# A change to a kernel

A Trainium2 kernel in raw Bass. Each change is traced through the code before it is run; then its result is given, and at the end why.

## The inputs

From the reference program:

~~~python
D_MODEL = 1024
BATCH = 1
SEQ = 1024
DEPTH = 1
CHUNK = 64
HEAD_DIM = 64
A_HEADS = 8
A_KV_HEADS = 2
A_GROUP = A_HEADS // A_KV_HEADS
A_WINDOW = 128
A_WIN_CHUNKS = A_WINDOW // CHUNK
REL_BUCKETS = 32
REL_MAX_DIST = 128
B_HEADS = 4
B_KEY_DIM = 64
B_VAL_DIM = 64
C_HEADS = 4
C_HEAD_DIM = 64
C_GROUPS = 2
C_STATE = 64
C_CONV = 4
D_HEADS = 4
D_QBLOCK = 128
N_BRANCH = 4
A_Q_W = A_HEADS * HEAD_DIM
A_KV_W = A_KV_HEADS * HEAD_DIM
B_K_W = B_HEADS * B_KEY_DIM
B_V_W = B_HEADS * B_VAL_DIM
C_INNER = C_HEADS * C_HEAD_DIM
C_BC_W = C_GROUPS * C_STATE
C_CONV_DIM = C_INNER + 2 * C_BC_W
D_W = D_HEADS * HEAD_DIM
IN_SPLITS = (A_Q_W, A_KV_W, A_KV_W, B_K_W, B_K_W, B_V_W, B_V_W, C_INNER, C_CONV_DIM, C_HEADS, D_W, D_W, D_W, D_HEADS, N_BRANCH * D_MODEL)
D_IN = sum(IN_SPLITS)
N_EXPERTS = 64
N_EXPERT_GROUPS = 8
TOPK_GROUPS = 4
TOP_K = 6
EXPERT_FF = 256
SHARED_FF = 256
ROUTED_SCALE = 2.5
MOE_BLOCK = 128
MOE_BLOCKS_PER_STEP = 8
DEEPNORM_ALPHA = (2.0 * DEPTH) ** 0.25
~~~

The reference program's inputs, by name, type and shape:

~~~text
x: float32 [1, 1024, 1024]
ln_in_g: float32 [1024]
ln_in_b: float32 [1024]
w_in: float32 [1, 1024, 7432]
a_sinks: float32 [1, 8]
rel_bias: float32 [32, 8]
b_lower_bounds: float32 [1, 256]
b_norm_w: float32 [1, 256]
c_conv_w: float32 [1, 4, 512]
c_conv_b: float32 [1, 512]
c_dt_bias: float32 [1, 4]
c_a_log: float32 [1, 4]
c_d_skip: float32 [1, 4]
c_norm_w: float32 [1, 256]
d_f_bias: float32 [1, 4]
w_br_a: float32 [1, 512, 1024]
w_br_b: float32 [1, 256, 1024]
w_br_c: float32 [1, 256, 1024]
w_br_d: float32 [1, 256, 1024]
w_out: float32 [1, 1024, 1024]
ln1_g: float32 [1, 1024]
ln1_b: float32 [1, 1024]
w_router: float32 [1, 1024, 64]
router_bias: float32 [1, 64]
w_exp_gate: float32 [1, 64, 1024, 256]
w_exp_up: float32 [1, 64, 1024, 256]
w_exp_down: float32 [1, 64, 256, 1024]
w_sh_gate: float32 [1, 1024, 256]
w_sh_up: float32 [1, 1024, 256]
w_sh_down: float32 [1, 256, 1024]
ln2_g: float32 [1, 1024]
ln2_b: float32 [1, 1024]
~~~

## The kernel

This version passes the check below. Parts that the changes do not touch are left out, as marked.

~~~python
from contextlib import ExitStack
import numpy as np
import concourse.bass as bass
from concourse import mybir
F32 = mybir.dt.float32
BF16 = mybir.dt.bfloat16
U32 = mybir.dt.uint32
I32 = mybir.dt.int32
ALU = mybir.AluOpType
ACT = mybir.ActivationFunctionType
AX = mybir.AxisListType
P = 128
D = 1024
T = 1024
KT = D // P
NT = T // P
HALF = 512
HD = 64
# ... lines 19 to 22 left out
NE, TOPK, GROUPS, TOPG = 64, 6, 8, 4
# ... lines 24 to 30 left out
SPILLED = GATES_A + GATES_B + GATES_C + GATES_D
# ... lines 32 to 39 left out
R2 = R1 + 8192
R3 = R2 + 8192
WK = R3 + 6400
ARENA = WK + 5400
# ... lines 44 to 48 left out
def bcast(ap, shape):
    return ap.to_broadcast(shape)
def setup(nc, ctx, ins):
    g = Shared()
    g.nc, g.ctx, g.ins = nc, ctx, ins
    def sb(name, shape, dt=F32):
        return ctx.enter_context(nc.sbuf_tensor(name, shape, dt))
# ... lines 56 to 58 left out
    def sem(name):
        stage_sems.append(keep(name))
        return stage_sems[-1]
# ... lines 62 to 65 left out
    g.sb, g.sem, g.keep, g.release = sb, sem, keep, release
    g.arena = sb("arena", [P, ARENA])
    def region(at, *dims):
        n = int(np.prod(dims))
        assert at + n <= ARENA
        names = "abcd"[:len(dims)]
        ap = g.arena[:, at:at + n]
        if len(dims) == 1:
            return ap
        kw = {c: d for c, d in zip(names, dims)}
        return ap.rearrange(f"p ({' '.join(names)}) -> p {' '.join(names)}", **kw)
    g.region = region
    g.bank = ctx.enter_context(nc.psum_tensor("banks", [P, 8, HALF], F32))
    g.hT = region(HT0, KT, T)
    g.yT = region(YT0, 10, T)
    g.wslot = [region(W0 + i * SLOT, KT, 256) for i in range(2)]
    g.qA = region(R1, A_PAIRS, T)
    g.kA = region(R1 + 4096, 2, HD + T)
    g.vA = region(R1 + 4096 + 2 * (HD + T), NT, P)
    g.qB = region(R2, 2, T)
    g.fB = region(R2 + 2048, 2, T)
    g.igB = region(R2 + 4096, NT, 512)
    g.cX = region(R3, 4, T + 3)
    g.zC = region(R3 + 4 * (T + 3), NT, 256)
    g.qD = region(R1, 2, T)
# ... lines 91 to 98 stand in the diff
    g.dskip = sb("dskip", [P, 4])
    g.rowbias, g.rowlog = sb("rowbias", [8, 1]), sb("rowlog", [8, 1])
    g.lbB = sb("lbB", [P, 2])
    g.normB, g.normC = sb("normB", [P, 2]), sb("normC", [P, 2])
    g.convw, g.convb = sb("convw", [P, 4, 4]), sb("convb", [P, 4])
    g.relb, g.onehot = sb("relb", [32, A_HEADS]), region(YT0 + 9 * T, 256)[0:32]
    g.index, g.list, g.flag = sb("index", [P, 4, 2], U32), sb("list", [P, 4, 3]), sb("flag", [P, 2])
    g.row_to = sb("row_to", [P, 2], U32)
    g.relwide = region(WK + 3584, A_HEADS, P)[0:32]
    g.const_ready, g.params = keep("const_ready"), keep("params")
# ... lines 109 to 111 left out
def plan_slots(g):
    w = g.ins["w_in"][0].rearrange("(k p) n -> p k n", p=P)
    S = []
    def slot(pieces, units):
        S.append(Slot(pieces=[(at, w[:, :, c:c + n]) for at, c, n in pieces], units=units))
# ... lines 117 to 128 left out
    slot([(0, CDT, 4), (4, DF, 4)], fm(lambda act, h, bank: [(g.rows[:, h * HALF:(h + 1) * HALF], bank)], 0, 8))
# ... lines 130 to 144 left out
    g.S = S
    g.slots_a = len(S)
    gate_slots(g, 0, GATES_A)
    g.slots_b = len(S)
    slot(whole(DQ), fm(plain(g.qD[:, 0, :])) + fm(plain(g.qD[:, 1, :]), P))
    slot(whole(DK), fm(halves(g.kD[:, 0], 0)) + fm(halves(g.kD[:, 1], 0), P))
    slot(whole(DV), tm(wide(g.vD, 0), 0, 256, 2))
    gate_slots(g, GATES_A, GATES_A + GATES_B)
    g.slots_c = len(S)
    gate_slots(g, GATES_A + GATES_B, GATES_A + GATES_B + GATES_C)
    g.slots_d = len(S)
    gate_slots(g, GATES_A + GATES_B + GATES_C, SPILLED)
    g.slots_merge = len(S)
    gate_slots(g, SPILLED, KT // 2 * 4)
    g.U = [(n, u) for n, s in enumerate(S) for u in s.units]
    g.first_unit = [sum(len(s.units) for s in S[:n]) for n in range(len(S) + 1)]
# ... lines 161 to 164 left out
def gate_slots(g, first, last):
    w = g.ins["w_in"][0].rearrange("(k p) n -> p k n", p=P)
    for q in range(first, last):
        jj, b = divmod(q, 4)
        c = GATE + b * D + jj * 256
        g.S.append(Slot(pieces=[(0, w[:, :, c:c + 256])],
# ... lines 171 to 174 left out
    for at, src in g.S[n].pieces:
# ... lines 176 to 184 left out
    n, (kind, col, width, at, _) = g.U[u]
# ... lines 186 to 189 left out
    w, bank = g.wslot[n % 2], proj_bank(g, u, banks)
    if kind == "fm":
        mm = pe.matmul(bank[0:width], w[:, q, col:col + width], g.hT[:, q, at * HALF:(at + 1) * HALF],
                       start=(q == 0), stop=(q == KT - 1))
# ... lines 194 to 203 left out
    n, (kind, col, width, at, place) = g.U[u]
    act.wait_ge(g.proj_ready, u + 1)
    bank = proj_bank(g, u, banks)
# ... lines 207 to 209 left out
def filler(g, pe, first_slot, last_slot):
    parts = [(u, q) for u in range(g.first_unit[first_slot], g.first_unit[last_slot]) for q in range(KT)]
    def fill(n=None):
        n = len(parts) if n is None else n
        for u, q in parts[:n]:
            project_part(g, pe, u, q, (6, 7))
        del parts[:n]
# ... lines 217 to 223 left out
def stager(g, act, first_slot, last_slot, staging):
    units = list(range(g.first_unit[first_slot], g.first_unit[last_slot]))
    done = [0]
    def stage(n=None):
        n = len(units) if n is None else min(n, len(units))
        for u in units[done[0]:n]:
            stage_gate(g, act, u, staging)
        done[0] = max(done[0], n)
    return stage
# ... lines 233 to 241 left out
def norm_in(g):
    nc, sem, bank = g.nc, g.sem, g.bank
    x = g.region(YT0, NT, D)
    stats, mv = g.sb("stats0", [P, NT, 2, 6]), g.sb("mv0", [P, NT, 2])
    rstd = g.sb("rstd0", [P, NT])
    relval = g.region(WK + A_HEADS * WIN, A_HEADS, 256)
    skew = nc.dram_tensor("skew", [P * A_HEADS * 256], F32, kind="Internal").ap()
    g.biasA = g.region(WK, A_HEADS, WIN)
    stat_done, mean_done, var_eps, std_done, rstd_done = map(sem, (
        "stat_done", "mean_done", "var_eps", "std_done", "rstd_done"))
    x_in = [sem(f"x_in{m}") for m in range(NT)]
    x_normed, xT_ready, xT_read = sem("x_normed"), sem("xT_ready"), [sem("xT_read0"), sem("xT_read1")]
    zeroed, rel_wide, rel_ready, rel_read, rel_stored, bias_in = map(sem, (
        "zeroed", "rel_wide", "rel_ready", "rel_read", "rel_stored", "bias_in"))
    xt = g.ins["x"][0].rearrange("(m p) d -> m p d", p=P)
    with nc.Block() as block:
# ... lines 258 to 283 left out
            sp.dma_start(skew.rearrange("(p n) -> p n", p=P),
                         relval.rearrange("p a b -> p (a b)")).then_inc(rel_stored, 16)
            sp.wait_ge(rel_stored, 16)
            wide = A_HEADS * 256
            view = bass.AP(tensor=skew.tensor, offset=63, ap=[[wide - 1, P], [256, A_HEADS], [1, WIN]])
            sp.dma_start(g.biasA, view).then_inc(bias_in, 16)
            sp.wait_ge(bias_in, 16)
        @block.gpsimd
        def _(pool):
# ... lines 293 to 299 stand in the diff
                               pattern=[[1, P]], channel_multiplier=-1).then_inc(g.const_ready, 1)
            pool.affine_select(out=g.neg_above[:], in_=g.neg_above[:], compare_op=ALU.is_ge, fill=NEG, base=0,
                               pattern=[[-1, P]], channel_multiplier=1).then_inc(g.const_ready, 1)
        @block.scalar
        def _(act):
            def turned(h):
                for k in range(0, KT, 2):
                    i = h * KT + k
                    act.wait_ge(xT_ready, i + 1)
# ... lines 309 to 322 left out
        def _(dve):
# ... lines 324 to 352 left out
            dve.tensor_copy(g.relwide, bcast(g.relb[:].unsqueeze(2), [32, A_HEADS, P])).then_inc(rel_wide, 1)
            turned(0)
            normalize(1)
            turned(1)
        @block.tensor
        def _(pe):
            def bias_rows():
                pe.wait_ge(rel_wide, 1)
                for h in range(A_HEADS):
                    mm = pe.matmul(bank[:, 4 + h // 2, (h % 2) * 256:(h % 2 + 1) * 256],
# ... lines 363 to 369 stand in the diff
                pe.wait_ge(x_normed, 4 * (h + 1))
                for k in range(KT):
                    i = h * KT + k
                    if i >= 4:
                        pe.wait_ge(xT_read[i % 2], (i - 4) // 2 + 1)
                    for m in range(4):
                        mm = pe.transpose(bank[:, i % 4, m * P:(m + 1) * P],
                                          x[:, 4 * h + m, k * P:(k + 1) * P], g.ident[:])
                    mm.then_inc(xT_ready, 1)
def project(g):
# ... lines 380 to 382 left out
    zero_pad = g.sem("zero_pad")
    with g.nc.Block() as block:
        @block.sync
        def _(sp):
            for n in range(2, g.slots_a + 2):
                load_slot(g, sp, n)
        @block.gpsimd
        def _(pool):
            pool.memset(g.kA[:, :, 0:HD], 0.0).then_inc(zero_pad, 1)
            pool.memset(g.cX[:, :, 0:3], 0.0).then_inc(zero_pad, 1)
            pool.wait_ge(zero_pad, 2)
            pool.memset(g.kA[HD:P, 0, HD:], 0.0).then_inc(zero_pad, 1)
            pool.wait_ge(zero_pad, 3)
            pool.memset(g.kA[0:HD, 1, HD:], 0.0).then_inc(zero_pad, 1)
        @block.tensor
        def _(pe):
            for u in range(n_units):
                project_unit(g, pe, u, banks)
        @block.scalar
        def _(act):
            for u in range(n_units):
                read_unit(g, act, u, banks)
def mix_a(g):
    nc, sem, bank = g.nc, g.sem, g.bank
    probs = [g.region(WK + 1536 + 512 * i, 2, 256) for i in range(2)]
    probsT = [g.region(WK + 2560 + 512 * i, 2, 2, P) for i in range(2)]
    y = g.region(WK + 3584, A_HEADS * HD)
    maxA, negA = g.sb("maxA", [P, NT, 2, 4]), g.sb("negA", [P, NT, 2, 4])
    sumA, sinkA = g.sb("sumA", [P, NT, 2, 4]), g.sb("sinkA", [P, NT, 2, 4])
    N = NT * 4
    staging = g.region(WK + 4864, HALF)
    (scores, rowmax, negmax, probs_done, pT_ready, pT_read, pv_done, sink_gap, sink_exp, den_done, rden,
     y_done, yT_ready, yT_read, masked) = [sem("a_" + n) for n in (
         "scores", "rowmax", "negmax", "probs", "pT_ready", "pT_read", "pv", "sink_gap", "sink_exp", "den",
# ... lines 417 to 419 left out
    def read_yT(act, m):
        act.wait_ge(yT_ready, m + 1)
        act.activation(g.yT[:, 0:4, m * P:(m + 1) * P], bank[:, 4 + m % 2, :].rearrange("p (c n) -> p c n", c=4),
                       ACT.Copy).then_inc(yT_read, 1)
    with nc.Block() as block:
        @block.sync
        def _(sp):
            spill_gates(g, sp, g.slots_a, g.slots_b, staging)
        @block.gpsimd
        def _(pool):
            for b in range(2):
                pool.memset(probs[b], 0.0).then_inc(masked, 1)
            pool.wait_ge(masked, 2)
            pool.memset(g.biasA[0:HD, :, P:WIN], 8 * NEG).then_inc(masked, 1)
            pool.wait_ge(masked, 3)
            pool.memset(g.biasA[HD:P, :, 0:HD], 8 * NEG).then_inc(masked, 1)
        @block.tensor
        def _(pe):
# ... lines 438 to 470 left out
            fill = filler(g, pe, g.slots_a, g.slots_b)
# ... lines 472 to 532 left out
        def _(act):
            stage = stager(g, act, g.slots_a, g.slots_b, staging)
# ... lines 535 to 552 left out
def mix_b(g):
    nc, sem, bank = g.nc, g.sem, g.bank
    N = 2 * NT
# ... lines 556 to 558 left out
    at = WK + 2048
# ... lines 560 to 571 left out
    zeroed = g.sem("zero_kd")
    (lb0, lb1, lb2, lb3, sig, gate, keyed, floored, logged, scanned, cleared, gap, gap_min, gap_exp, kf, qg, qg_min,
     qg_exp, qz_done, expb_done, qdec_done, klast, kdec_done, att_ready, att_read, att_cut, kT_ready, kT_read, o_ready,
     o_read, u_ready, st_done, gt, silu1, silu2, sqd, ssd, sse, ssq, ssr, n1, n2, yT_ready, yT_read) = [
        sem("b_" + n) for n in (
# ... lines 577 to 590 left out
    def cut(pool, u):
        pool.wait_ge(att_read, u + 1)
        pool.affine_select(out=att[u % 2], in_=att[u % 2], compare_op=ALU.is_ge, fill=0.0, base=0,
                           pattern=[[0, 2], [1, P]], channel_multiplier=-1).then_inc(att_cut, 1)
    with nc.Block() as block:
        @block.sync
        def _(sp):
            spill_gates(g, sp, g.slots_b, g.slots_c, staging)
        @block.gpsimd
        def _(pool):
            pool.memset(g.kD[HD:P, :, 0, :], 0.0).then_inc(zeroed, 1)
            pool.wait_ge(zeroed, 1)
            pool.memset(g.kD[0:HD, :, 1, :], 0.0).then_inc(zeroed, 1)
            pool.wait_ge(zeroed, 2)
# ... lines 605 to 610 left out
            for u in range(N):
# ... lines 612 to 616 left out
                pool.tensor_tensor(gapsb[u % 2], bcast(mids(j, m).unsqueeze(2), [P, NSUB, P]),
                                   bcast(b.unsqueeze(1), [P, NSUB, P]), ALU.subtract).then_inc(gap, 1)
# ... lines 619 to 622 left out
        def _(act):
# ... lines 624 to 663 left out
            act.wait_ge(kdec_done, N)
# ... lines 665 to 676 left out
        def _(dve):
# ... lines 678 to 701 left out
            for u in range(N):
# ... lines 703 to 707 left out
                dve.tensor_tensor(qgap, b.rearrange("p (i s) -> p i s", i=NSUB),
                                  bcast(mids(j, m).unsqueeze(2), [P, NSUB, SUB]), ALU.subtract).then_inc(qg, 1)
# ... lines 710 to 714 left out
                dve.tensor_tensor(gapsb[k], gapsb[k], bcast(kk.unsqueeze(1), [P, NSUB, P]), ALU.mult).then_inc(kf, 1)
# ... lines 716 to 736 left out
            dve.wait_ge(kf, N)
# ... lines 738 to 753 left out
            for m in range(NT):
                o = o_all[:, m, :].rearrange("p (h n) -> p h n", h=4)
                dve.tensor_tensor(o, o, bcast(ss[:, m, :].unsqueeze(2), [P, 4, HD]), ALU.mult).then_inc(n1, 1)
        @block.tensor
        def _(pe):
            fill = filler(g, pe, g.slots_b, g.slots_c)
# ... lines 760 to 772 left out
            def turn_key(u):
# ... lines 774 to 776 left out
                pe.transpose(bank[:, 2, 0:P], kdec, g.ident[:]).then_inc(kT_ready, 1)
            def outputs(u):
# ... lines 779 to 785 left out
                pe.matmul(out, qdec, state[:, j].rearrange("p h n -> p (h n)"), start=True, stop=True,
                          skip_group_check=True)
# ... lines 788 to 817 left out
def mix_c(g):
    nc, sem, bank = g.nc, g.sem, g.bank
# ... lines 820 to 823 left out
    at = WK
# ... lines 825 to 835 left out
    sel, sel2 = g.region(at + 4096, 4, P)[0:8], g.region(at + 4608, 2, P)[0:8]
# ... lines 837 to 842 left out
    s = {n: sem("c_" + n) for n in names}
# ... lines 844 to 848 left out
    with nc.Block() as block:
        @block.sync
        def _(sp):
            spill_gates(g, sp, g.slots_c, g.slots_d, staging)
        @block.gpsimd
        def _(pool):
            pool.memset(keep, 1.0).then_inc(s["keepd"], 1)
            pool.wait_ge(s["keepd"], 1)
            pool.memset(keep[0:4, 0:T:P], 0.0).then_inc(s["keepd"], 1)
            pool.memset(state, 0.0).then_inc(s["clear"], 1)
            pool.wait_ge(s["silu"], 3)
            pool.wait_ge(s["clear"], 1)
            pool.memset(cz, 0.0).then_inc(s["clear"], 1)
            for m in range(NT):
                pool.wait_ge(s["tmr"], m + 1)
                if m:
                    pool.wait_ge(s["yr"], m)
                pool.tensor_tensor(skip.rearrange("p (h n) -> p h n", h=4),
                                   tm[:, 0:256].rearrange("p (h n) -> p h n", h=4),
                                   bcast(g.dskip[:].unsqueeze(2), [P, 4, HD]), ALU.mult).then_inc(s["skip"], 1)
        @block.scalar
        def _(act):
            stage = stager(g, act, g.slots_c, g.slots_d, staging)
            act.activation(neglog[:], g.rowlog[:], ACT.Exp).then_inc(s["nl"], 1)
            act.wait_ge(s["z1"], 1)
            act.activation(ab, g.rows[:], ACT.Abs).then_inc(s["z2"], 1)
# ... lines 875 to 913 left out
            for m in range(NT):
                act.wait_ge(s["yT"], m + 1)
# ... lines 916 to 918 left out
                ins.then_inc(s["yTr"], 1)
            stage()
        @block.vector
        def _(dve):
# ... lines 923 to 926 left out
            dve.tensor_scalar(g.rows[:], g.rows[:], g.rowbias[:], neg_row, ALU.add, ALU.mult).then_inc(s["z1"], 1)
# ... lines 928 to 939 left out
            dve.tensor_copy(sel, bcast(g.ident[0:8, 0:4].unsqueeze(2), [8, 4, P])).then_inc(s["sel"], 1)
            dve.tensor_copy(sel2[:, :, 0:HD], bcast(g.ident[0:8, 0:2].unsqueeze(2), [8, 2, HD])).then_inc(s["sel"], 1)
            dve.tensor_copy(sel2[:, :, HD:P], bcast(g.ident[0:8, 2:4].unsqueeze(2), [8, 2, HD])).then_inc(s["sel"], 1)
# ... lines 943 to 961 left out
            for m in range(NT):
# ... lines 963 to 966 left out
                dve.tensor_tensor(xdt.rearrange("p (h n) -> p h n", h=4),
                                  tm[:, 0:256].rearrange("p (h n) -> p h n", h=4),
                                  bcast(cols[:, m, 0, 0:4].unsqueeze(2), [P, 4, HD]), ALU.mult).then_inc(s["xdt"], 1)
                dve.wait_ge(s["E"], 4 * (m + 1))
                dve.wait_ge(s["CB"], m + 1)
                dve.tensor_tensor(att.rearrange("p (a r) n -> p a r n", a=2),
                                  E.rearrange("p (a r) n -> p a r n", a=2),
                                  bcast(bank[:, 3, 0:256].rearrange("p (a n) -> p a n", a=2).unsqueeze(2),
                                        [P, 2, 2, P]), ALU.mult).then_inc(s["att"], 1)
                dve.wait_ge(s["eb"], m + 1)
                dve.tensor_tensor(cdec, eb, bcast(tile(xc[:, 3, :], m).unsqueeze(1), [P, 2, P]),
# ... lines 978 to 981 left out
                dve.tensor_tensor(xdec.rearrange("p (h n) -> p h n", h=4), xdt.rearrange("p (h n) -> p h n", h=4),
                                  bcast(E[:, :, P - 1:P], [P, 4, HD]), ALU.mult).then_inc(s["xdec"], 1)
# ... lines 984 to 1010 left out
            for m in range(NT):
                o = o_all[:, m, :].rearrange("p (h n) -> p h n", h=2)
                dve.tensor_tensor(o, o, bcast(ss[:, m, :].unsqueeze(2), [P, 2, P]), ALU.mult).then_inc(s["n1"], 1)
        @block.tensor
        def _(pe):
            fill = filler(g, pe, g.slots_c, g.slots_d)
            fill(22)
            pe.wait_ge(s["summed"], 1)
            for m in range(NT):
                pe.transpose(bank[:, 5, 16 * m:16 * m + 8], tile(sp_rows, m), g.ident[0:8, 0:8])
                mm = pe.transpose(bank[:, 5, 16 * m + 8:16 * m + 16], tile(dec_rows, m), g.ident[0:8, 0:8])
            mm.then_inc(s["colsT"], 1)
            fill(14)
            pe.wait_ge(s["sel"], 3)
            pe.wait_ge(s["colsr"], 2)
            pe.wait_ge(s["silu"], 4)
            pe.wait_ge(s["cpad"], 2)
            for m in range(NT):
                if m:
                    pe.wait_ge(s["tmr"], m)
                for i in range(3):
                    mm = pe.transpose(bank[:, 0, i * P:(i + 1) * P], tile(xc[:, i, :], m), g.ident[:])
# ... lines 1033 to 1039 stand in the diff
                                   start=False, stop=True, skip_group_check=True)
                mm.then_inc(s["rowsb"], 1)
                if m:
                    pe.wait_ge(s["eb"], m)
                for r in range(2):
                    mm = pe.matmul(bank[:, 2, r * P:(r + 1) * P], sel2[:, r, :], tile(dec_rows, m),
                                   start=True, stop=True)
                mm.then_inc(s["eb0"], 1)
                fill(2)
# ... lines 1049 to 1052 left out
                fill(3)
# ... lines 1054 to 1060 left out
                for r in range(2):
                    pe.matmul(y[:, r::2, :], cdec[:, r, :], state[:, r::2, :],
                              start=(r == 0), stop=True, skip_group_check=True)
                pe.wait_ge(s["att"], m + 1)
                pe.wait_ge(s["xdt"], m + 1)
                for h in range(4):
                    mm = pe.matmul(y[:, h, :], att[:, h, :], xdt[:, h * HD:(h + 1) * HD],
                                   start=False, stop=True, skip_group_check=True)
                mm.then_inc(s["y"], 1)
                fill(3)
                pe.wait_ge(s["xdec"], m + 1)
                pe.matmul(bank[:, 5, 0:256], tm[:, 256:384], xdec, start=True, stop=True).then_inc(s["u"], 1)
            fill(16)
            for m in range(NT):
                pe.wait_ge(s["n1"], m + 1)
                if m >= 2:
                    pe.wait_ge(s["yTr"], m - 1)
                for j in range(2):
                    mm = pe.transpose(bank[:, m % 2, j * P:(j + 1) * P], o_all[:, m, j * P:(j + 1) * P], g.ident[:])
                mm.then_inc(s["yT"], 1)
            fill()
def mix_d(g):
    nc, sem, bank = g.nc, g.sem, g.bank
    N = 4 * NT
# ... lines 1085 to 1095 stand in the diff
    staging = g.region(WK + 4864, HALF)
# ... lines 1097 to 1107 stand in the diff
                    pe.wait_ge(s["P"], u - 1)
                    pe.wait_ge(s["mx"], u - 1)
# ... lines 1110 to 1121 stand in the diff
                pe.wait_ge(s["P"], u + 1)
                if h == 2 and i:
                    pe.wait_ge(s["yTr"], i)
                for c, tiles in enumerate(groups(i)):
                    if c:
                        fill(2)
                    n = first_turn[u] + c
                    if n:
                        pe.wait_ge(s["pTr"], n)
                    for kt in tiles:
                        mm = pe.transpose(bank[:, 4, (kt % 4) * P:(kt % 4 + 1) * P],
                                          probs[u % 2][:, kt * P:(kt + 1) * P], g.ident[:])
                    mm.then_inc(s["pT"], 1)
            def values(u):
                i, h = divmod(u, 4)
                pe.wait_ge(s["pTr"], first_turn[u + 1])
# ... lines 1138 to 1142 left out
                mm.then_inc(s["pv"], 1)
            def turn_y(i):
                pe.wait_ge(s["y"], i + 1)
                pe.wait_ge(s["pTr"], first_turn[min(4 * i + 6, N)])
                for c in range(2):
                    mm = pe.transpose(bank[:, 4, c * P:(c + 1) * P], y[:, c * P:(c + 1) * P], g.ident[:])
                mm.then_inc(s["yT"], 1)
            for i in range(N + 2):
                if i < N:
                    score(i)
# ... lines 1153 to 1159 stand in the diff
                        turn_y((i - 2) // 4 - 1)
            turn_y(NT - 1)
# ... lines 1162 to 1169 stand in the diff
                flat = bank[:, 2 * (u % 2):2 * (u % 2) + 2, :].rearrange("p b n -> p (b n)")
                dve.tensor_reduce(mx[:, i, h:h + 1], flat[:, 0:(i + 1) * P], AX.X, ALU.max).then_inc(s["mx"], 1)
                dve.wait_ge(s["mx"], u + 1)
                dve.tensor_scalar(neg[:, i, h:h + 1], mx[:, i, h:h + 1], -0.125, None, ALU.mult).then_inc(s["neg"], 1)
            def turned(u):
                i, h = divmod(u, 4)
                if u >= 2:
                    dve.wait_ge(s["pv"], u - 1)
                for c, tiles in enumerate(groups(i)):
                    dve.wait_ge(s["pT"], first_turn[u] + c + 1)
                    dve.tensor_copy(probsT[u % 2][:, tiles.start:tiles.stop, :].rearrange("p a n -> p (a n)"),
                                    bank[:, 4, 0:len(tiles) * P]).then_inc(s["pTr"], 1)
            def norm(i):
                dve.wait_ge(s["P"], 4 * i + 4)
                dve.reciprocal(den[:, i], den[:, i]).then_inc(s["rd"], 1)
                dve.wait_ge(s["rd"], i + 1)
                dve.wait_ge(s["pv"], 4 * i + 4)
                if i:
                    dve.wait_ge(s["yT"], i)
                dve.tensor_tensor(y.rearrange("p (h n) -> p h n", h=4),
                                  bank[:, 5, 0:256].rearrange("p (h n) -> p h n", h=4),
                                  bcast(den[:, i].unsqueeze(2), [P, 4, HD]), ALU.mult).then_inc(s["y"], 1)
            for i in range(N + 2):
                if i < N:
                    maxes(i)
                if 1 <= i < N + 1:
# ... lines 1196 to 1199 left out
        def _(act):
            def read_yT(i):
                act.wait_ge(s["yT"], i + 1)
                act.activation(g.yT[:, 8:10, i * P:(i + 1) * P],
                               bank[:, 4, 0:256].rearrange("p (c n) -> p c n", c=2), ACT.Copy).then_inc(s["yTr"], 1)
            stage = stager(g, act, g.slots_d, g.slots_merge, staging)
            for u in range(N):
                i, h = divmod(u, 4)
                act.wait_ge(s["neg"], u + 1)
                if u >= 2:
                    act.wait_ge(s["pT"], first_turn[u - 1])
# ... lines 1211 to 1217 stand in the diff
            stage()
WBR = R1
MERGED = WBR + 10 * D
WOUT = MERGED + KT * T
def merge(g):
    nc, sem, bank = g.nc, g.sem, g.bank
    banks = (6, 7)
    N, S = len(g.gate_unit), 4 * SPILLED
    order = sorted(range(N), key=lambda v: (v + 0.5) / S if v < S else (v - S) / (N - S))
# ... lines 1227 to 1230 left out
    s = {n: sem("m_" + n) for n in "wbr br sig prod sum".split()}
    gate_in = [sem(f"gate_in{i}") for i in range(3)]
# ... lines 1233 to 1239 left out
    with nc.Block() as block:
        @block.sync
        def _(sp):
            for a, w in zip(tiles, (g.ins["w_br_a"], g.ins["w_br_b"], g.ins["w_br_c"], g.ins["w_br_d"])):
                sp.dma_start(wbr[:, a.start:a.stop, :], w[0].rearrange("(k p) n -> p k n", p=P)).then_inc(s["wbr"], 16)
            for p, v in enumerate(order):
                if p == 3:
                    sp.dma_start(g.region(WOUT, KT, D),
                                 g.ins["w_out"][0].rearrange("(k p) n -> p k n", p=P)).then_inc(wout_in, 16)
                if v < S:
                    if p >= 3:
                        sp.wait_ge(s["sum"], p - 2)
                    sp.dma_start(sig[p % 3], g.gates[v]).then_inc(gate_in[p % 3], 16)
                elif v % 4 == 3:
                    n = g.U[g.gate_unit[v]][0]
                    if n + 2 < len(g.S):
                        load_slot(g, sp, n + 2)
        @block.tensor
        def _(pe):
            ahead = [v for v in order if v >= S][:2]
            for v in ahead:
                project_unit(g, pe, g.gate_unit[v], banks)
            for p, v in enumerate(order):
                j, b, h = place(v)
                if v >= S and v not in ahead:
                    project_unit(g, pe, g.gate_unit[v], banks)
                if p == 0:
                    pe.wait_ge(s["wbr"], 64)
                if p >= 2:
                    pe.wait_ge(s["prod"], p - 1)
                for k in tiles[b]:
                    mm = pe.matmul(bank[:, 4 + p % 2, :], wbr[:, k, j * P:(j + 1) * P],
                                   g.yT[:, k, h * HALF:(h + 1) * HALF],
                                   start=(k == tiles[b][0]), stop=(k == tiles[b][-1]))
                mm.then_inc(s["br"], 1)
        @block.scalar
        def _(act):
            for p, v in enumerate(order):
                if v < S:
                    back[p % 3] += 1
                    act.wait_ge(gate_in[p % 3], 16 * back[p % 3])
                    act.activation(sig[p % 3], sig[p % 3], ACT.Sigmoid).then_inc(s["sig"], 1)
                else:
                    u = g.gate_unit[v]
                    act.wait_ge(g.proj_ready, u + 1)
                    if p >= 3:
                        act.wait_ge(s["sum"], p - 2)
                    act.activation(sig[p % 3], proj_bank(g, u, banks), ACT.Sigmoid).then_inc(g.proj_read, 1)
        @block.vector
        def _(dve):
            read = 0
            for p, v in enumerate(order):
                if v < S:
                    read += 1
                    dve.wait_ge(s["sig"], read)
                else:
                    dve.wait_ge(g.proj_read, g.gate_unit[v] + 1)
                dve.wait_ge(s["br"], p + 1)
                dve.tensor_tensor(sig[p % 3], sig[p % 3], bank[:, 4 + p % 2, :], ALU.mult).then_inc(s["prod"], 1)
        @block.gpsimd
        def _(pool):
            for p, v in enumerate(order):
                j, b, h = place(v)
                pool.wait_ge(s["prod"], p + 1)
                dst = merged[:, j, h * HALF:(h + 1) * HALF]
                if b == 0:
                    pool.tensor_copy(dst, sig[p % 3]).then_inc(s["sum"], 1)
                else:
                    pool.wait_ge(s["sum"], p)
                    pool.tensor_tensor(dst, dst, sig[p % 3], ALU.add).then_inc(s["sum"], 1)
BASE = YT0
SHARED = R1
LISTS = 47104
def out_norm(g):
    nc, sem, bank = g.nc, g.sem, g.bank
# ... lines 1315 to 1322 left out
    base = g.region(BASE, NT, D)
    g.base = base
    at = WOUT + KT * D
# ... lines 1326 to 1331 left out
    sel, rbias, iota64 = take(NE), take(NE), take(NE)
# ... lines 1333 to 1340 left out
    s = {n: sem("o_" + n) for n in (
        "w scaled mix st ag ve sd rs xn b T0 Tr lg lgr gu si hid hT hTr dn base iota chain").split()}
    flat2 = lambda a: bank[:, a:a + 2, :].rearrange("p b n -> p (b n)")
    with nc.Block() as block:
        @block.sync
        def _(sp):
            def row(a):
                return a.rearrange("(a n) -> a n", a=1).to_broadcast([P, D])
            loads = [(wgu[:, :, 0:FF], g.ins["w_sh_gate"][0].rearrange("(k p) n -> p k n", p=P)),
                     (wgu[:, :, FF:], g.ins["w_sh_up"][0].rearrange("(k p) n -> p k n", p=P)),
                     (wdn, g.ins["w_sh_down"][0].rearrange("(k p) n -> p k n", p=P)),
                     (wr, g.ins["w_router"][0].rearrange("(k p) n -> p k n", p=P)),
                     (g1, row(g.ins["ln1_g"][0])), (b1, row(g.ins["ln1_b"][0]))]
            for dst, src in loads:
                sp.dma_start(dst, src).then_inc(s["w"], 16)
            sp.dma_start(rbias, g.ins["router_bias"][0].rearrange("(a n) -> a n", a=1).to_broadcast([P, NE])
                         ).then_inc(s["w"], 16)
            for m in range(NT):
                sp.wait_ge(s["b"], m + 1)
                sp.dma_start(g.h1_rows[m * P:(m + 1) * P, :], h1[m % 2]).then_inc(g.h1_stored[m % 2], 16)
        @block.tensor
        def _(pe):
# ... lines 1363 to 1406 left out
            def down(m):
                pe.wait_ge(s["hTr"], m + 1)
                if m:
                    pe.wait_ge(s["base"], m)
# ... lines 1411 to 1428 left out
        def _(dve):
            dve.tensor_scalar(scaled, g.ident[:], ALPHA, None, ALU.mult).then_inc(s["scaled"], 1)
            dve.wait_ge(s["w"], 112)
            def norm(m):
# ... lines 1433 to 1442 left out
                if m >= 2:
                    sum_base(m - 2)
                    dve.wait_ge(s["T0"], m - 1)
                    dve.wait_ge(s["base"], m - 1)
# ... lines 1447 to 1452 left out
            def sum_base(m):
                dve.wait_ge(s["dn"], m + 1)
                dve.scalar_tensor_tensor(out=base[:, m, :], in0=h1[m % 2], scalar=ALPHA, in1=flat2(6),
                                         op0=ALU.mult, op1=ALU.add).then_inc(s["base"], 1)
# ... lines 1457 to 1501 left out
        def _(pool):
            pool.iota(iota64, pattern=[[1, NE]], base=0, channel_multiplier=0,
                      allow_small_or_imprecise_dtypes=True).then_inc(s["iota"], 1)
            pool.iota(iota8, pattern=[[1, GROUPS]], base=0, channel_multiplier=0,
                      allow_small_or_imprecise_dtypes=True).then_inc(s["iota"], 1)
# ... lines 1507 to 1533 left out
def route(g):
    nc, sem, bank = g.nc, g.sem, g.bank
    at = 0
# ... lines 1537 to 1548 left out
    before, ones = take(P), take(P)
# ... lines 1550 to 1557 left out
    s = {n: sem("r_" + n) for n in "k0 k1 sc ch cnt fin".split()}
    step = [0]
    g.exp_in = [g.keep(f"exp_in{i}") for i in range(4)]
    with nc.Block() as block:
        @block.sync
        def _(sp):
            for e in range(3):
                load_expert(g, sp, e)
        @block.gpsimd
        def _(pool):
# ... lines 1568 to 1573 left out
            pool.memset(ones, 1.0).then_inc(s["k0"], 1)
# ... lines 1575 to 1578 left out
            pool.affine_select(out=before, in_=before, compare_op=ALU.is_gt, fill=0.0, base=0,
                               pattern=[[1, P]], channel_multiplier=-1).then_inc(s["k1"], 1)
# ... lines 1581 to 1585 left out
        def _(act):
            act.activation(chosen, g.chosen, ACT.Copy).then_inc(s["ch"], 1)
            act.activation(scores, g.scores, ACT.Copy).then_inc(s["sc"], 1)
        @block.tensor
        def _(pe):
            pe.wait_ge(s["k1"], 1)
            pe.wait_ge(s["ch"], 1)
            for m in range(NT):
                mm = pe.matmul(bank[:, 0, m * NE:(m + 1) * NE], before, chosen[:, m, :],
                               start=True, stop=(m == 0))
                for a in range(m):
                    mm = pe.matmul(bank[:, 0, m * NE:(m + 1) * NE], ones, chosen[:, a, :],
                                   start=False, stop=(a == m - 1))
            for m in range(NT):
                mm = pe.matmul(bank[:, 1, 0:NE], ones, chosen[:, m, :], start=(m == 0), stop=(m == NT - 1))
            mm.then_inc(s["cnt"], 1)
# ... lines 1602 to 1639 left out
def overflow_tables(g, dve, part, then):
    ovhot = g.region(R1, 48, NE)
    over, ovend, ones, iota48 = g.over, g.ovend, g.ones64, g.iota48
# ... lines 1643 to 1661 left out
def load_expert(g, sp, e, slot=None, sems=None):
# ... lines 1663 to 1669 left out
def experts(g):
    nc, sem, bank = g.nc, g.sem, g.bank
# ... lines 1672 to 1674 left out
    s = {n: sem("e_" + n) for n in names}
    gathered, stored = [sem(f"gathered{k}") for k in range(4)], [sem("stored0"), sem("stored1")]
# ... lines 1677 to 1699 left out
        def _(sp):
            def load(i, c):
                sp.wait_ge(s["down"], val(i, c) + 1)
                load_expert(g, sp, val(i, c) + 4, c)
            sp.wait_ge(gathered[2], 16)
            load_expert(g, sp, 3)
            with sp.Fori(0, NE // 4 - 1) as i:
                for c in range(4):
                    load(i, c)
# ... lines 1709 to 1870 left out
    at = [0]
# ... lines 1872 to 1916 left out
        mm = pe.transpose(g.bank[:, k // 4, (k % 4) * P:(k % 4 + 1) * P], cols[:, k, :], g.ident[:])
    return mm
def up_products(g, pe, xT, slot):
    wgu, _ = expert_weights(g, slot)
    for k in range(KT):
        mm = pe.matmul(g.bank[:, 2, :], xT[:, k, :], wgu[:, k, :], start=(k == 0), stop=(k == KT - 1))
# ... lines 1923 to 1926 left out
        mm = pe.transpose(g.bank[:, 3, k * P:(k + 1) * P], cols[:, k, :], g.ident[:])
    return mm
def down_products(g, pe, hidT, slot):
    _, wdn = expert_weights(g, slot)
# ... lines 1931 to 1935 left out
def overflow(g):
    nc, sem, bank = g.nc, g.sem, g.bank
    w = expert_work(g)
    names = "places q lst list flag idx turned xTa xTb up silu hid hT hTr down ya yb to gathered stored free".split()
    s = {n: sem("v_" + n) for n in names}
    places = g.region(LISTS, P)
    loaded = [sem("v_loaded")]
# ... lines 1943 to 1949 left out
        def _(sp):
            def body(o, e):
                sp.wait_ge(s["down"], o + 1)
                load_expert(g, sp, e, 0, loaded)
            blocks(sp, body)
# ... lines 1955 to 1998 left out
        def _(act):
            def body(o, e):
                act.wait_ge(s["turned"], o + 1)
                act.activation(w.xT[:, 0:4, :].rearrange("p k n -> p (k n)"), bank[:, 0, :],
                               ACT.Copy).then_inc(s["xTa"], 1)
                act.wait_ge(s["up"], o + 1)
                act.activation(w.silu, bank[:, 2, 0:FF], ACT.Silu).then_inc(s["silu"], 1)
                act.wait_ge(s["hT"], o + 1)
                act.activation(w.hidT.rearrange("p k n -> p (k n)"), bank[:, 3, 0:FF], ACT.Copy).then_inc(s["hTr"], 1)
                act.wait_ge(s["down"], o + 2)
                act.activation(w.y[0][:, 0:HALF], bank[:, 4, :], ACT.Copy, scale=w.list[:, 0, 2:3]).then_inc(s["ya"], 1)
            blocks(act, body, False)
        @block.gpsimd
        def _(pool):
            w.bounds = g.bounds
            def body(o, e):
                pool.wait_ge(s["idx"], o + 1)
                gather_rows(g, pool, w, 0, 0).then_inc(s["gathered"], 16)
                pool.wait_ge(s["ya"], o + 1)
                pool.wait_ge(s["yb"], o + 1)
                pool.wait_ge(s["to"], o + 1)
                scatter_rows(g, pool, w, 0).then_inc(s["stored"], 16)
                pool.wait_ge(s["stored"], (o + 1) * 16)
                pool.sem_inc(s["free"], 1)
            pool.sem_inc(s["free"], 1)
            blocks(pool, body, False)
def finish(g):
    nc, sem, bank = g.nc, g.sem, g.bank
    rows = [g.region(YT0 + 8192 + TOPK * D * i, TOPK, D) for i in range(3)]
    g2, b2 = g.region(0, D), g.region(D, D)
    res = [g.region(2 * D + D * i, D) for i in range(2)]
    base = g.base
    stats, mv, rstd = g.stats, g.mv, g.rstd
    names = "gb four five a d st ag ve sd rs xn g2 b2".split()
    s = {n: sem("f_" + n) for n in names}
    four_in = [sem(f"four_in{i}") for i in range(3)]
    two_in = [sem(f"two_in{i}") for i in range(3)]
    out_done = [sem("out_done0"), sem("out_done1")]
# ... lines 2037 to 2040 left out
    with nc.Block() as block:
        @block.sync
        def _(sp):
            for dst, src in ((g2, g.ins["ln2_g"][0]), (b2, g.ins["ln2_b"][0])):
                sp.dma_start(dst, src.rearrange("(a n) -> a n", a=1).to_broadcast([P, D])).then_inc(s["gb"], 16)
            for m in range(NT):
                if m >= 3:
                    sp.wait_ge(s["d"], m - 2)
                    sp.wait_ge(s["four"], m - 2)
                sp.dma_start(rows[m % 3][:, 0:4, :], y[m][:, 0:4, :]).then_inc(four_in[m % 3], 16)
                sp.dma_start(rows[m % 3][:, 4:, :], y[m][:, 4:, :]).then_inc(two_in[m % 3], 16)
        @block.tensor
        def _(pe):
            for m in range(NT):
                pe.wait_ge(four_in[m % 3], 16 * (m // 3 + 1))
                if m >= 2:
                    pe.wait_ge(s["a"], m - 1)
                for h in range(2):
                    for k in range(4):
                        mm = pe.matmul(bank[:, 2 * (m % 2) + h, :], g.ident[:],
                                       rows[m % 3][:, k, h * HALF:(h + 1) * HALF], start=(k == 0), stop=(k == 3))
                mm.then_inc(s["four"], 1)
        @block.gpsimd
        def _(pool):
            def two_sum(m):
                r = rows[m % 3]
                pool.wait_ge(two_in[m % 3], 16 * (m // 3 + 1))
                pool.tensor_tensor(r[:, 4, :], r[:, 4, :], r[:, 5, :], ALU.add).then_inc(s["five"], 1)
            for m in range(NT):
                two_sum(m)
# ... lines 2071 to 2099 left out
        def _(act):
            for m in range(NT):
                act.wait_ge(s["ve"], m + 1)
                act.activation(rstd[:], rstd[:], ACT.Sqrt).then_inc(s["sd"], 1)
                if m:
                    store(act, m - 1)
            store(act, NT - 1)
            for k in range(2):
                act.wait_ge(out_done[k], 16 * NT // 2)
# ... lines 2109 to 2156 left out
~~~

## The check

Each version is built for the chip and then run in the instruction-level simulator with its race detector on. The run must end, and the outputs must be finite and agree with the reference within bounds. A version can fail by a data race, a semaphore race, a deadlock, NaN or inf, wrong values, a read of memory that it has not written, or a refusal by the build. The simulator fills memory that was never written with NaN and refuses most reads of bytes that still belong to an earlier tile.

## Change 1, to the kernel above

~~~diff
--- before.py
+++ after.py
@@ -91,8 +91,9 @@
     g.kD = region(R1 + 2048, 2, 2, T)
     g.vD = region(R1 + 2048 + 4096, NT, 256)
     g.ident = sb("ident", [P, P])
-    g.neg_below = sb("neg_below", [P, P])
-    g.neg_above = sb("neg_above", [P, P])
+    g.ident16 = sb("ident16", [P, P], BF16)
+    g.neg_below = sb("neg_below", [P, P], BF16)
+    g.neg_above = sb("neg_above", [P, P], BF16)
     g.g_in, g.b_in = sb("g_in", [P, KT]), sb("b_in", [P, KT])
     g.rows = sb("rows", [8, T])
     g.sinks = sb("sinks", [P, A_HEADS])
@@ -293,7 +294,10 @@
             pool.memset(g.ident[:], 0.0).then_inc(zeroed, 1)
             pool.memset(g.neg_below[:], 0.0).then_inc(zeroed, 1)
             pool.memset(g.neg_above[:], 0.0).then_inc(zeroed, 1)
-            pool.wait_ge(zeroed, 3)
+            pool.memset(g.ident16[:], 0.0).then_inc(zeroed, 1)
+            pool.wait_ge(zeroed, 4)
+            pool.affine_select(out=g.ident16[:], in_=g.ident16[:], compare_op=ALU.not_equal, fill=1.0, base=0,
+                               pattern=[[-1, P]], channel_multiplier=1).then_inc(g.const_ready, 1)
             pool.affine_select(out=g.ident[:], in_=g.ident[:], compare_op=ALU.not_equal, fill=1.0, base=0,
                                pattern=[[-1, P]], channel_multiplier=1).then_inc(g.const_ready, 1)
             pool.affine_select(out=g.neg_below[:], in_=g.neg_below[:], compare_op=ALU.is_ge, fill=NEG, base=0,
@@ -363,7 +367,7 @@
                                    g.relwide[:, h, :], g.onehot, start=True, stop=True)
                     if h % 2:
                         mm.then_inc(rel_ready, 1)
-            pe.wait_ge(g.const_ready, 3)
+            pe.wait_ge(g.const_ready, 4)
             for h in range(2):
                 if h:
                     bias_rows()
@@ -1033,7 +1037,7 @@
                 mm.then_inc(s["tmT"], 1)
                 if m:
                     pe.wait_ge(s["E"], 4 * m)
-                pe.matmul(bank[:, 1, :], g.ident[:], bcast(g.neg_below[:].unsqueeze(1), [P, 4, P]),
+                pe.matmul(bank[:, 1, :], g.ident16[:], bcast(g.neg_below[:].unsqueeze(1), [P, 4, P]),
                           start=True, stop=True, skip_group_check=True)
                 for h in range(4):
                     mm = pe.matmul(bank[:, 1, h * P:(h + 1) * P], sel[:, h, :], tile(dec_rows, m),
@@ -1085,11 +1089,12 @@
     probs = [g.region(WK + 1024 * i, T) for i in range(2)]
     probsT = [g.region(WK + 2048 + 1024 * i, NT, P) for i in range(2)]
     y = g.region(WK + 4096, 256)
-    sel = g.region(WK + 4352, 4, P)[0:8]
+    drop, qO = g.region(R2, T)[0:8], g.region(R2 + T, 2, T)
     mx, neg = g.sb("maxD", [P, NT, 4]), g.sb("negD", [P, NT, 4])
     den = g.sb("denD", [P, NT, 4])
     s = {n: sem("d_" + n) for n in
-                           "sel S mx neg P pT pTr pv rd y yT yTr".split()}
+                           "drop odd ones S mx neg P pT pTr pv rd y yT yTr".split()}
+    drop_in = sem("d_drop_in")
     def groups(i):
         return [range(a, min(a + 4, i + 1)) for a in range(0, i + 1, 4)]
     first_turn = [sum(len(groups(v // 4)) for v in range(u)) for u in range(N + 1)]
@@ -1097,11 +1102,24 @@
     with nc.Block() as block:
         @block.sync
         def _(sp):
+            sp.wait_ge(s["drop"], 1)
+            for h in range(4):
+                at = HD if h % 2 == 0 else 0
+                sp.dma_start(g.kD[at:at + 1, h // 2, h % 2, :], drop[4 + h:5 + h, :]).then_inc(drop_in, 16)
             spill_gates(g, sp, g.slots_d, g.slots_merge, staging)
+        @block.gpsimd
+        def _(pool):
+            pool.tensor_copy(qO[HD:P], g.qD[HD:P]).then_inc(s["odd"], 1)
+            pool.memset(qO[0:HD], 0.0).then_inc(s["odd"], 1)
+            pool.wait_ge(s["odd"], 2)
+            pool.memset(qO[0:1], 1.0).then_inc(s["ones"], 1)
+            pool.memset(g.qD[HD:HD + 1], 1.0).then_inc(s["ones"], 1)
         @block.tensor
         def _(pe):
             fill = filler(g, pe, g.slots_d, g.slots_merge)
-            pe.wait_ge(s["sel"], 1)
+            fill(10)
+            pe.wait_ge(s["ones"], 2)
+            pe.wait_ge(drop_in, 64)
             def score(u):
                 i, h = divmod(u, 4)
                 if u >= 2:
@@ -1110,12 +1128,11 @@
                 for c in range(0, (i + 1) * P, HALF):
                     n = min(HALF, (i + 1) * P - c)
                     out = bank[:, 2 * (u % 2) + c // HALF, 0:n]
-                    pe.matmul(out, g.qD[:, h // 2, i * P:(i + 1) * P], g.kD[:, h // 2, h % 2, c:c + n],
+                    q = (g.qD, qO)[h % 2]
+                    pe.matmul(out, q[:, h // 2, i * P:(i + 1) * P], g.kD[:, h // 2, h % 2, c:c + n],
                               start=True, stop=True, skip_group_check=True)
-                    mm = pe.matmul(out, sel[:, h, :], g.rows[:, c:c + n],
-                                   start=False, stop=True, skip_group_check=True)
                 out = bank[:, 2 * (u % 2) + i // 4, (i % 4) * P:(i % 4 + 1) * P]
-                pe.matmul(out, g.ident[:], g.neg_above[:], start=False, stop=True,
+                pe.matmul(out, g.ident16[:], g.neg_above[:], start=False, stop=True,
                           skip_group_check=True).then_inc(s["S"], 1)
             def turn(u):
                 i, h = divmod(u, 4)
@@ -1153,7 +1170,7 @@
                 fill(2 if i < N // 2 else 1)
                 if 1 <= i < N + 1:
                     turn(i - 1)
-                fill(3 if i < N // 2 else 0)
+                fill(2 if i < N // 2 else 1)
                 if i >= 2:
                     values(i - 2)
                     if i > 2 and (i - 2) % 4 == 0:
@@ -1162,8 +1179,7 @@
             fill()
         @block.vector
         def _(dve):
-            dve.tensor_scalar(sel, bcast(g.ident[0:8, 4:8].unsqueeze(2), [8, 4, P]), -8.0, None,
-                              ALU.mult).then_inc(s["sel"], 1)
+            dve.tensor_scalar(drop, g.rows[:], -8.0, None, ALU.mult).then_inc(s["drop"], 1)
             def maxes(u):
                 i, h = divmod(u, 4)
                 dve.wait_ge(s["S"], u + 1)
@@ -1211,7 +1227,7 @@
                 flat = bank[:, 2 * (u % 2):2 * (u % 2) + 2, :].rearrange("p b n -> p (b n)")
                 act.activation(probs[u % 2][:, 0:(i + 1) * P], flat[:, 0:(i + 1) * P], ACT.Exp, scale=0.125,
                                bias=neg[:, i, h:h + 1], accum_out=den[:, i, h:h + 1]).then_inc(s["P"], 1)
-                stage((3 * u + 2 * min(u, N // 2)) // KT)
+                stage((10 + 2 * u + 2 * min(u, N // 2)) // KT)
                 if u >= 6 and (u - 6) % 4 == 0:
                     read_yT((u - 6) // 4)
             read_yT(NT - 1)
~~~

### Trace

1. The hunks, in order.
- setup: adds `ident16` in BF16 and turns `neg_below` and `neg_above` into BF16.
- norm_in pool: a fourth memset, `zeroed` wait 3→4, and an extra `affine_select` that increments `const_ready`.
- norm_in PE: `const_ready` wait 3→4.
- mix_c PE: the bank 1 mask matmul uses `ident16`.
- mix_d names: `sel` goes. `drop` (R2) and `qO` (R2+1024) come, with semaphores drop, odd, ones and `drop_in`.
- mix_d sync: four row DMAs into `kD` before `spill_gates`.
- mix_d pool: new block that builds `qO` and writes ones rows.
- mix_d PE: `fill(10)`, two new waits, `sel` matmul removed, `qO` for odd heads, bf16 mask matmul, second fill changed to 2/1.
- DVE: `drop` replaces `sel`. ACT: new stage formula.

2. Constants. The memsets of ident, neg_below, neg_above and ident16 give `zeroed` = 4, and the pool waits for 4. Each select then follows its own memset, and their cross-core ordering is held by that wait. The selects are ident16, ident, neg_below and neg_above, so `const_ready` reaches 4, exactly what `pe.wait_ge(g.const_ready, 4)` asks. Could the PE begin before `ident` is complete? Every total of 4 needs all four increments, so no. `ident16`'s own readers are in later blocks. Whether left-out lines wait on `const_ready` cannot be seen.

3. Space. `ident16` adds 256 bytes per partition, and each mask shrinks from 512 to 256, so the total falls by 256 bytes.

4. Mask matmuls. Both operands are now bf16: `g.ident16[:]` with `neg_below` in mix_c and with `neg_above` in mix_d. 0 and 1 are exact in bf16, while NEG is rounded by under one percent, harmless for a mask that only has to be very negative. The output stays fp32 in PSUM. In mix_c the mask has `start=True` over 512 columns, one bank, and the fp32 matmuls add with `start=False`. In mix_d the fp32 score matmul has `start=True` and the bf16 mask adds to its diagonal tile. Does the accumulate depend on operand dtype? Per the Trainium skill's PSUM page, a matmul without the first flag adds wherever the written bit is set, and the opening matmul set those columns. The sum is right.

5. Regions in mix_d. `vD` starts at R1+6144 and holds 8·256 = 2048, ending at R1+8192 = R2. `drop` is R2..R2+1024 and `qO` is R2+1024..R2+3072, below R3 = R2+8192. They overlap `qB` and the start of `fB`, which belong to mix_b. `probs`, `probsT`, `y` and `staging` are all at WK and above. `merge` takes `WBR = R1` in a later block. Any mix_c buffer that lies in R2 is over by the block's end, and mix_d's printed readers take no such buffer.

6. Arithmetic of the folded row. Formerly `sel[:, h, :]` was -8 at row 4+h, so column c got -8·rows[4+h, c] for every query. Now `drop = rows * -8.0`.
- h=0: `at`=64, target kD[64, 0, 0, :], source drop[4]. The stationary operand is `qD`, whose row 64 is set to 1.0. Rows 65..127 of qD hold the odd head, against kD[65:128, :, 0, :], zeroed in mix_b by `pool.memset(g.kD[HD:P, :, 0, :], 0.0)`.
- h=1: `at`=0, target kD[0, 0, 1, :], source drop[5]. `qO` has row 0 = 1, rows 1..63 = 0, rows 64..127 the odd query.
- h=2 and h=3: index h//2 = 1, sources drop[6], drop[7].
The question whether row 64 of qD destroys the odd head's first feature is answered by `q = (g.qD, qO)[h % 2]`: odd heads read `qO`, copied beforehand. Even heads need only rows 0..63 of qD. The values agree with the old form.

7. Ordering in the pool block. The copy reads qD[64:128]; `wait_ge(s["odd"], 2)` stands before the memset of qD[64:65] and of qO[0:1]. Hence neither the WAR on qD nor the WAW on qO row 0 is open. PE waits `ones` ≥ 2, and both ones increments come after odd = 2, so copy and zero fill are covered too. Two ones memsets touch different bytes. Starts 0 and 64 with widths 64 and 1 are within SBUF, so the pool meets no PSUM operand.

8. DMAs. SP waits `drop` ≥ 1, the DVE's first instruction, which has no wait. Four DMAs share `drop_in`, but the only wait is 64, which needs all 16 units of each. The DMA page of the Trainium skill warns about intermediate values of shared counts; none is used. Each source is [1, 1024] and each target [1, 1024], fp32 both sides, so no cast on the SP queue. PE has not read kD before this wait, because `fill(10)` touches only hT, weight slots and banks 6 and 7.

9. `fill(10)` and startup. It issues unit 0 and two parts of unit 1. Weight slots run two ahead (`load_slot(g, sp, n)` up to `slots_a + 2`, later `n + 2` in merge), so the first slot should not depend on this block's SP; `spill_gates`' body is not printed. Even if SP were needed, its wait ahead of `spill_gates` is only on the DVE.

10. Can ACT's stage outrun the PE? After P(u), ACT wants (10+2u+2min(u,16))//8 units.
- u=0: 1 unit = 8 parts, already in `fill(10)`.
- u=6: 34//8 = 4 units = 32 parts; before turn(7) in iteration 8 PE has issued 10+32+2 = 44.
- u=16: 74//8 = 9 units = 72 parts; 10+64 = 74 are issued by the end of iteration 15.
- u=31: 104 parts; by the end of iteration 31 PE has issued 10+64+32 = 106.
PE never stops at a wait that needs an ACT step beyond a starved stage.

11. Can PE starve on banks 6/7? Before turn(i-1) it may issue part index 11+4i, in unit (11+4i)//8, needing the unit two earlier read. ACT can reach stage(i), since turn(i-2) is done and score(i) issued, giving (10+4i)//8 units. i=6: unit 4 needs 3 read, stage offers 4. i=33: last part 109, unit 13, needs 12, stage(31) offers 13. ACT's `read_yT(0)` at u=6 comes after stage(6), and `turn_y(0)` is issued in iteration 6; `read_yT(6)` at u=30 pairs with iteration 30. The final `fill()` is after `turn_y(NT - 1)`, and ACT's last `stage()` follows its read. No cycle appears.

12. Removed pieces. The `sel` wait went with its matmuls. The mask's `then_inc(s["S"], 1)` still closes each score in PE order. Banks stay 0-3 scores, 4 turns, 5 values, 6-7 fill.

13. Weighing. The riskiest new access is the PE read of kD rows 64 and 0 after row DMAs, closed by `pe.wait_ge(drop_in, 64)`; the overwritten qD row is closed by `pool.wait_ge(s["odd"], 2)`. What remains is unseen use of the bf16 masks or of R2. The forecast is that the version passes.

Verdict before the run: it passes the check (chance of passing: 88 in 100).

### Result

The version deadlocked.

~~~text
DeadlockException: Deadlock detected!
simulate(): machine quiescent with 14 timeline(s) still parked — deadlock:
  Core 0: PE waits for ACT, ACT waits for PE.
  The program has branches, so an instruction said to be still to come may never run.
  Core 0: PE is stuck at I-5034 (Matmult, kernel.py:193): proj_read (Sem103) is 96 and must be >= 97. ACT I-5761 (Activation, kernel.py:224) would add 1, but comes 4 instructions after I-5755, where ACT is stuck; 21 more instructions would add to it.
  Core 0: ACT is stuck at I-5755 (Activation, kernel.py:1219): d_yT (Sem248) is 4 and must be >= 5. PE I-5058 (Matmult, kernel.py:1165) would add 1, but comes 20 instructions after I-5034, where PE is stuck; 3 more instructions would add to it.
  Core 0: PL is stuck at I-5821 (EventSemaphore, just before kernel.py:63): barrier_Pool_Activation_PE_DVE_SP_gather (Sem96) i
~~~

## Trying a fix

PE wants `proj_read` 97, ACT wants `d_yT` 5: `read_yT(4)`, after stage(22). Step 11 left out `fill(2)` under `if c:` in `turn`, which runs for u >= 16. PE issues 10 + 64 parts through iteration 15, 2 in iteration 16, then 1 + 2 + 1 = 4 each: 96 through iteration 21. Iteration 22's first fill opens unit 12, whose bank needs unit 10 read: 11 units. ACT's `stage((10 + 2 * u + 2 * min(u, N // 2)) // KT)` gives 86 // 8 = 10, and `turn_y(4)` follows that fill. The message's Pool line is cut. One repair is to let `stage` follow four parts per iteration in both halves; mending that formula keeps the change's fills. No other printed stager call has it.

~~~diff
--- before.py
+++ after.py
@@ -1228,5 +1228,5 @@
                 act.activation(probs[u % 2][:, 0:(i + 1) * P], flat[:, 0:(i + 1) * P], ACT.Exp, scale=0.125,
                                bias=neg[:, i, h:h + 1], accum_out=den[:, i, h:h + 1]).then_inc(s["P"], 1)
-                stage((10 + 2 * u + 2 * min(u, N // 2)) // KT)
+                stage((10 + 4 * u) // KT)
                 if u >= 6 and (u - 6) % 4 == 0:
                     read_yT((u - 6) // 4)
~~~

At u=22, 98 // 8 = 12 units are allowed, so unit 12 can start. PE has issued 4u+14 parts by the end of iteration u up to 15, then 4u+12 up to u=29, where its 128 parts end: never fewer than ACT may want. At the tail, the last unit, 15, opens with part 120 in iteration 28 and needs 14 read; stage(28) allows 122 // 8 = 15. The tail is sufficient. A fault later in the block or in `merge`, hidden so far, is the main risk. Chance of passing: 88 in 100.

The patched version passed the check.

The pass confirms that the new quota breaks the cycle on this schedule and that no second fault appeared in the check; the patched version was not run on a chip. The patch cures the fault, adds no wait and keeps the change's fills. Step 11 and the try state as fact that a unit waits until the unit two before it has been read: the wait's line is left out, so that is a likely reading, which the message's count fits.

## Why change 1 failed

The rule, from the semaphore waits themselves: two engines hang when each waits for an increment that the other has queued behind its own wait. Before the quota's engine waits on the filler's engine, a quota that releases banks must therefore cover what the filler demands ahead of the increment waited for.

Before the change the two agreed. For late u the slope of `3 * u` equalled one outer part plus the two in `turn`, with the other `fill` at 0.

These are real semaphore waits, so a chip would hang too; not run.

The trace in hindsight. Steps 10 and 11 went wrong. They credited each iteration from 16 on with two parts and never counted the filler in `turn`. Step 10's "by the end of iteration 31 PE has issued 10+64+32 = 106" follows from that; the fills ask for 10 + 64 + 2 + 15·4 = 136, more than the 128 parts that the filler holds.

Step 11's "last part 109" at i = 33 fails likewise, and its own formula `11+4i` contradicts that number. That formula is itself too high from i = 16 on, where the first `fill` issues one part: the index is 74 at i = 16 and 4i + 8 from i = 17 to i = 29, the iteration in which the parts run out. Its quota `(10+4i)//8` was also false past i = 16, because `min(u, N // 2)` stops growing there. It sampled only i = 6 and i = 33, so its "No cycle appears" was not earned and was false.

A check of i = 22, with the fills in `turn` and the code's own quota, would have shown a demand of 11 reads against 10. The removed formula was a further clue: the change raised the second late fill from 0 to 1 but lowered the quota's late slope from 3 to 2, where 4 was due. The patched version has that slope.

To carry over. When a change re-paces filler work on one engine and its reader's quota on another, count every filler call, including those inside helpers, and compare issued parts with the quota each iteration, above all where the reader next waits on the first engine.
